# A change to a kernel

A Trainium2 kernel in Tile. Each change is traced through the code before it is run; then its result is given, and at the end why.

## The inputs

From the reference program:

~~~python
D_MODEL = 1024
BATCH = 1
SEQ = 512
DEPTH = 2
GRID_W = 64
D_MIX = D_MODEL
N_ATT_HEADS = 8
HEAD_DIM = 64
D_ATT = N_ATT_HEADS * HEAD_DIM
D_LRU = D_MIX - D_ATT
N_LRU_BLOCKS = 8
LRU_BLOCK = D_LRU // N_LRU_BLOCKS
WIN_H_MAX = 8
WIN_W = 16
CONV_LRU = 4
LRU_PAD = (2, 1)
LRU_C = 8.0
D_FF = 3 * D_MODEL
CONV_FFN = 3
D_IN = 3 * D_ATT + 2 * D_LRU
EPS = 1e-6
kernel_name = "hymba_natten_rglru_convffn_encoder"
_drawn_inputs = setup_inputs
def setup_inputs(seed: int = 0) -> dict:
    key = jax.random.key(seed)
    ks = jax.random.split(key, 20)
    f32 = jnp.float32
    nrm = lambda k, shape, s: jax.random.normal(k, shape, f32) * s
    a_c = jax.random.uniform(ks[8], (DEPTH, 2, D_LRU), f32, 0.9, 0.999)
    a0 = a_c ** (1.0 / LRU_C)
    lru_lam = jnp.log(a0) - jnp.log1p(-a0)
    return {
        "x": nrm(ks[0], (BATCH, SEQ, D_MODEL), 1.0),
        "g_mix": 1.0 + nrm(ks[1], (DEPTH, D_MODEL), 0.02),
        "w_in": nrm(ks[2], (DEPTH, D_MODEL, D_IN), D_MODEL ** -0.5),
        "rel_bias": nrm(ks[3], (DEPTH, N_ATT_HEADS, 2 * WIN_H_MAX - 1, 2 * WIN_W - 1), 0.5),
        "conv_lru_w": nrm(ks[4], (DEPTH, CONV_LRU, D_LRU), CONV_LRU ** -0.5),
        "conv_lru_b": nrm(ks[5], (DEPTH, D_LRU), 0.01),
        "lru_w": nrm(ks[6], (DEPTH, 2, 2, N_LRU_BLOCKS, LRU_BLOCK, LRU_BLOCK), LRU_BLOCK ** -0.5),
        "lru_b": nrm(ks[7], (DEPTH, 2, 2, D_LRU), 0.1),
        "lru_lam": lru_lam,
        "g_att": 1.0 + nrm(ks[9], (DEPTH, D_ATT), 0.02),
        "g_rec": 1.0 + nrm(ks[10], (DEPTH, D_LRU), 0.02),
        "w_out": nrm(ks[11], (DEPTH, D_MIX, D_MODEL), (2.0 * D_MIX) ** -0.5),
        "g_ffn": 1.0 + nrm(ks[12], (DEPTH, D_MODEL), 0.02),
        "w_up": nrm(ks[13], (DEPTH, D_MODEL, 2 * D_FF), D_MODEL ** -0.5),
        "conv_ffn_w": nrm(ks[14], (DEPTH, CONV_FFN, D_FF), CONV_FFN ** -0.5),
        "conv_ffn_b": nrm(ks[15], (DEPTH, D_FF), 0.01),
        "w_down": nrm(ks[16], (DEPTH, D_FF, D_MODEL), (2.0 * D_FF) ** -0.5),
        "g_final": 1.0 + nrm(ks[17], (D_MODEL,), 0.02),
    }
def setup_inputs(seed=0):
    import zlib
    import numpy as np
    out = dict(_drawn_inputs(seed))
    spreads = {}
    factors = {'g_att': 4.346, 'g_rec': 4.649, 'g_ffn': 4.16, 'conv_ffn_b': 8.0, 'g_final': 2.866}
    for name, (base, spread) in spreads.items():
        noise = np.random.default_rng([zlib.crc32(name.encode()), seed]).standard_normal(out[name].shape)
        drawn = base * np.exp(spread * noise) if base else spread * noise
        out[name] = __import__('jax').numpy.asarray(drawn.astype(out[name].dtype))
    for name, factor in factors.items():
        out[name] = (out[name] * factor).astype(out[name].dtype)
    return out
~~~

## The kernel

This version passes the check below.

~~~python
import math
from contextlib import ExitStack
import concourse.bass as bass
import concourse.tile as tile
from concourse import mybir
from concourse.masks import make_identity
from concourse._compat import with_exitstack
F32 = mybir.dt.float32
F32R = mybir.dt.float32r
AF = mybir.ActivationFunctionType
ALU = mybir.AluOpType
P = 128
D = 1024
T = 512
L = 2
H = 8
GW = 64
ROWS = T // GW
ND = D // P
DFF = 3 * D
NJ = DFF // P
DA = 512
NA = DA // P
EPS = 1e-6
MASKED = -1e30
HALF = NJ // 2
BLOCKS = [(0, 24, 0), (8, 32, 192), (24, 32, 192), (40, 24, 448)]
NBIAS = 640
def weight_plan():
    plan = []
    for l in range(L):
        def pairs(w, k0, nk, ms):
            for k in range(k0, k0 + nk, 2):
                plan.append((w, l, [(k + a, m) for a in range(2) for m in ms]))
        def column(w, m):
            plan.append((w, l, [(k, m) for k in range(8)]))
        pairs("w_in", 0, 8, [12, 13, 14, 15])
        for i in range(4):
            column("w_in", i)
            column("w_in", 4 + i)
            if i < 2:
                plan.append(("gate", l, [(2 * i + a, dg) for a in range(2) for dg in range(4)]))
        for i in range(8, 12):
            column("w_in", i)
        for i in range(16, 20):
            column("w_in", i)
        pairs("w_out", 0, 8, [0, 1, 2, 3])
        for m in range(4, 8):
            column("w_out", m)
        for hf in range(2):
            j0 = hf * HALF
            for j in range(j0, j0 + HALF):
                if j == 0:
                    pairs("w_up", 0, 8, [0, NJ, 1, NJ + 1])
                elif j > 1:
                    column("w_up", j)
                    column("w_up", NJ + j)
            pairs("w_down", j0, HALF, [0, 1, 2, 3])
            seq = [(j0 + k, m) for m in range(4, 8) for k in range(HALF)]
            for i in range(0, len(seq), 8):
                plan.append(("w_down", l, seq[i:i + 8]))
    return plan
COLS = {}
NCOLS = 0
for _l in range(L):
    for _n, _k in (("g_mix", 8), ("g_att", 4), ("g_rec", 4), ("g_ffn", 8), ("conv_lru_w", 16),
                   ("conv_lru_b", 4), ("conv_ffn_w", 72), ("conv_ffn_b", 24)):
        COLS[_n, _l] = NCOLS
        NCOLS += _k
for _n, _k in (("lru_b", 32), ("lru_lam", 16), ("g_final", 8)):
    COLS[_n] = NCOLS
    NCOLS += _k
@with_exitstack
def encoder(ctx: ExitStack, tc: tile.TileContext, x_d, w_d, cols_d, bias_d, out_d):
    nc = tc.nc
    plan = weight_plan()
    def pool(name, bufs, space=None):
        kw = {"space": space} if space is not None else {}
        return ctx.enter_context(tc.tile_pool(name=name, bufs=bufs, **kw))
    const = pool("const", 1)
    p_x = pool("p_x", 1)
    p_xg = pool("p_xg", 16)
    p_h = pool("p_h", 24)
    p_fb = pool("p_fb", 4)
    p_w4 = pool("p_w4", 1)
    p_t = pool("p_t", 12)
    p_r = pool("p_r", 3)
    p_s = pool("p_s", 8)
    p_raw = pool("p_raw", 4)
    p_hi = pool("p_hi", 4)
    p_lo = pool("p_lo", 4)
    p_b = pool("p_b", 2)
    PS = bass.MemoryType.PSUM
    ps_mm = pool("ps_mm", 3, PS)
    ps_s = pool("ps_s", 2, PS)
    ps_pt = pool("ps_pt", 2, PS)
    ps_o = pool("ps_o", 1, PS)
    def big(pl, tag, name, dt=F32):
        return pl.tile([P, T], dt, tag=tag, name=name)
    def psum(pl, name):
        return pl.tile([P, T], F32, tag="ps", name=name)
    def group_banks(which, name):
        if which == 0:
            return [psum(pl, f"{name}{i}") for i, pl in enumerate((ps_s, ps_s, ps_pt, ps_pt))]
        return [psum(pl, f"{name}{i}") for i, pl in enumerate((ps_mm, ps_mm, ps_mm, ps_o))]
    def f32(ap):
        return ap.bitcast(F32)
    def urgent(i=1):
        return tc.high_priority(offset=150) if i else ExitStack()
    raws, halves = {}, {}
    state = {"load": 0, "split": 0, "use": 0}
    AHEAD_LOAD, AHEAD_SPLIT = 6, 3
    def load_to(n):
        while state["load"] < min(n, len(plan)):
            i = state["load"]
            raws[i] = p_raw.tile([P, 1024], F32, tag="raw", name=f"raw{i}")
            nc.sync.dma_start(raws[i], w_d[i])
            state["load"] += 1
    def split_to(n):
        while state["split"] < min(n, len(plan)):
            i = state["split"]
            load_to(i + 1)
            raw = raws.pop(i)
            hi = p_hi.tile([P, 1024], F32R, tag="hi", name=f"hi{i}")
            lo = p_lo.tile([P, 1024], F32R, tag="lo", name=f"lo{i}")
            with urgent(i):
                nc.scalar.activation(hi, raw, AF.Copy)
                nc.vector.tensor_tensor(out=lo, in0=raw, in1=f32(hi), op=ALU.subtract)
            halves[i] = (hi, lo)
            state["split"] += 1
    def chunk(w, l, first):
        i = state["use"]
        assert plan[i][0] == w and plan[i][1] == l and plan[i][2][0] == first, (plan[i], w, l, first)
        split_to(i + 1 + AHEAD_SPLIT)
        load_to(i + 1 + AHEAD_LOAD)
        state["use"] += 1
        return halves.pop(i)
    def blk(c, i):
        return c[0][:, i * P:(i + 1) * P], c[1][:, i * P:(i + 1) * P]
    def mm3(ps, a, b, start, stop):
        nc.tensor.matmul(ps, a[0], b[0], start=start, stop=False)
        nc.tensor.matmul(ps, a[0], b[1], start=False, stop=False)
        nc.tensor.matmul(ps, a[1], b[0], start=False, stop=stop)
    def gemm_group(banks, w, l, k0, nk, ms, rhs, before_last=None):
        for k in range(0, nk, 2):
            if k == nk - 2 and before_last:
                before_last()
            rs = [rhs(k + a) for a in range(2)]
            c = chunk(w, l, (k0 + k, ms[0]))
            for a in range(2):
                for i in range(4):
                    mm3(banks[i], blk(c, 4 * a + i), rs[a], k + a == 0, k + a == nk - 1)
    def gemm_column(ps, w, l, m, rhs):
        c = chunk(w, l, (0, m))
        for k in range(8):
            mm3(ps, blk(c, k), rhs[k], k == 0, k == 7)
    cols = const.tile([P, NCOLS], F32, name="cols")
    x = []
    for k in range(ND):
        x.append(p_x.tile([P, T], F32, tag=f"x{k}", name=f"x{k}"))
    nc.scalar.dma_start(cols, cols_d)
    for k in range(ND):
        nc.sync.dma_start(x[k], x_d[k])
        if k % 2 == 0:
            load_to(k // 2 + 1)
    def col(name, i, l=None):
        o = COLS[name if l is None else (name, l)] + i
        return cols[:, o:o + 1]
    ones = const.tile([P, P], F32, name="ones")
    nc.gpsimd.memset(ones, 1.0)
    eps = const.tile([P, 1], F32, name="eps")
    nc.gpsimd.memset(eps, EPS)
    expo = const.tile([P, 4], F32, name="expo")
    nc.gpsimd.memset(expo, -0.5)
    ident = const.tile([P, P], F32, name="ident")
    make_identity(nc, ident)
    NL = 16
    lam = cols[:, COLS["lru_lam"]:COLS["lru_lam"] + NL]
    sp = const.tile([P, NL], F32, name="sp")
    spn = const.tile([P, NL], F32, name="spn")
    half_b = const.tile([P, 32], F32, name="half_b")
    def prepare_decay():
        e = const.tile([P, NL], F32, name="sp_e")
        s = const.tile([P, NL], F32, name="sp_s")
        s2 = const.tile([P, NL], F32, name="sp_s2")
        q = const.tile([P, NL], F32, name="sp_q")
        y = const.tile([P, NL], F32, name="sp_y")
        nc.vector.tensor_scalar(out=y, in0=lam, scalar1=-1.0, scalar2=None, op0=ALU.mult)
        nc.vector.tensor_tensor(out=s, in0=y, in1=lam, op=ALU.max)
        nc.scalar.activation(e, s, AF.Exp, scale=-1.0)
        nc.vector.tensor_scalar(out=s2, in0=e, scalar1=2.0, scalar2=None, op0=ALU.add)
        nc.vector.reciprocal(q, s2)
        nc.vector.tensor_tensor(out=s, in0=e, in1=q, op=ALU.mult)
        nc.vector.tensor_tensor(out=s2, in0=s, in1=s, op=ALU.mult)
        nc.vector.tensor_scalar(out=q, in0=s2, scalar1=1.0 / 17, scalar2=1.0 / 15, op0=ALU.mult, op1=ALU.add)
        for n in (13, 11, 9, 7, 5, 3, 1):
            nc.vector.tensor_tensor(out=q, in0=q, in1=s2, op=ALU.mult)
            nc.vector.tensor_scalar(out=q, in0=q, scalar1=1.0 / n, scalar2=None, op0=ALU.add)
        nc.vector.scalar_tensor_tensor(out=s, in0=s, scalar=2.0, in1=q, op0=ALU.mult, op1=ALU.mult)
        nc.vector.scalar_tensor_tensor(out=s, in0=y, scalar=0.0, in1=s, op0=ALU.max, op1=ALU.add)
        nc.vector.tensor_scalar(out=sp, in0=s, scalar1=4.0, scalar2=None, op0=ALU.mult)
        nc.vector.tensor_scalar(out=spn, in0=s, scalar1=-4.0, scalar2=None, op0=ALU.mult)
        nc.vector.tensor_scalar(out=half_b, in0=cols[:, COLS["lru_b"]:COLS["lru_b"] + 32],
                                scalar1=0.5, scalar2=None, op0=ALU.mult)
    def scaled_split(pl, tag, src, g, name):
        hi = big(pl, tag, name + "h", F32R)
        lo = big(pl, tag, name + "l", F32R)
        nc.scalar.activation(hi, src, AF.Copy, scale=g)
        nc.vector.scalar_tensor_tensor(out=lo, in0=src, scalar=g, in1=f32(hi), op0=ALU.mult, op1=ALU.subtract)
        return hi, lo
    def plain_split(pl, tag, src, name):
        hi = big(pl, tag, name + "h", F32R)
        lo = big(pl, tag, name + "l", F32R)
        nc.scalar.activation(hi, src, AF.Copy)
        nc.vector.tensor_tensor(out=lo, in0=src, in1=f32(hi), op=ALU.subtract)
        return hi, lo
    class Stats:
        def __init__(self, name):
            self.name = name
            self.acc = None
        def add(self, src):
            if self.acc is None:
                self.acc = big(p_r, "acc", self.name + "_acc")
                nc.scalar.activation(self.acc, src, AF.Square)
            else:
                sq = big(p_t, "t", self.name + "_sq")
                nc.scalar.activation(sq, src, AF.Square)
                nc.vector.tensor_tensor(out=self.acc, in0=self.acc, in1=sq, op=ALU.add)
        def columns(self, n):
            ps = psum(ps_mm, self.name + "_cps")
            for s in range(4):
                nc.tensor.matmul(ps[:, s:s + 1], self.acc[:, s * P:(s + 1) * P], ones[:, 0:1], start=True, stop=True)
            self.ms = p_s.tile([P, 4], F32, tag="ms", name=self.name + "_ms")
            nc.vector.tensor_scalar(out=self.ms, in0=ps[:, 0:4], scalar1=1.0 / n, scalar2=EPS,
                                    op0=ALU.mult, op1=ALU.add)
            self.r = p_s.tile([P, 4], F32, tag="rr", name=self.name + "_r")
            nc.gpsimd.tensor_tensor(out=self.r, in0=self.ms, in1=expo, op=ALU.pow)
            return self.r
        def rows(self, c):
            dg = big(p_t, "t", self.name + "_dg")
            for s in range(4):
                nc.vector.tensor_scalar(out=dg[:, s * P:(s + 1) * P], in0=ident, scalar1=c[:, s:s + 1], scalar2=None,
                                        op0=ALU.mult)
            ps = psum(ps_mm, self.name + "_rps")
            nc.tensor.matmul(ps, ones, dg, start=True, stop=True)
            r = big(p_r, "rb", self.name + "_rb")
            nc.scalar.activation(r, ps, AF.Copy)
            return r
        def rb(self, n):
            return self.rows(self.columns(n))
    def by_column(ap):
        return ap.rearrange("p (c r) -> p r c", r=ROWS)
    def by_row(ap):
        return ap.rearrange("p (r c) -> p r c", r=ROWS)
    class Scaled:
        def __init__(self, which, l):
            self.which, self.l = which, l
            self.st = Stats(f"{which}{l}")
            self.parts = {}
        def split(self, k):
            if k not in self.parts:
                self.parts[k] = scaled_split(p_xg, "xg", x[k], col(self.which, k, self.l),
                                             f"xg_{self.which}{self.l}_{k}")
            return self.parts[k]
        def ready(self, k):
            self.split(k)
            self.st.add(x[k])
    def layer(l, xn):
        xr_ps = group_banks(0, f"xr{l}_")
        rb = None
        def mix_norm():
            nonlocal rb
            if l == 0:
                for k in range(ND):
                    xn.ready(k)
            rb = xn.st.rb(D)
        gemm_group(xr_ps, "w_in", l, 0, 8, [12, 13, 14, 15], xn.split, mix_norm)
        xg = [xn.split(k) for k in range(ND)]
        if l == 0:
            prepare_decay()
        xc, xcs = [], []
        for t in range(4):
            xr = big(p_t, "t", f"xrs{l}_{t}")
            nc.vector.tensor_tensor(out=xr, in0=xr_ps[t], in1=rb, op=ALU.mult)
            c = big(p_h, "h", f"xc{l}_{t}")
            w = [col("conv_lru_w", 4 * k + t, l) for k in range(4)]
            nc.vector.tensor_scalar(out=c, in0=xr, scalar1=w[2], scalar2=col("conv_lru_b", t, l),
                                    op0=ALU.mult, op1=ALU.add)
            for dst, src, k in (((2, T), (0, T - 2), 0), ((1, T), (0, T - 1), 1), ((0, T - 1), (1, T), 3)):
                nc.vector.scalar_tensor_tensor(out=c[:, dst[0]:dst[1]], in0=xr[:, src[0]:src[1]], scalar=w[k],
                                               in1=c[:, dst[0]:dst[1]], op0=ALU.mult, op1=ALU.add)
            xc.append(c)
            xcs.append(plain_split(p_h, "h", c, f"xcs{l}_{t}"))
        fb = [None] * 4
        def lru_gates(t0, c):
            work = []
            four = p_w4.tile([P, 4 * T], F32, tag="w4", name=f"w4{l}{t0}")
            for t in (t0, t0 + 1):
                for d in range(2):
                    th_g = []
                    for g in range(2):
                        ps = psum(ps_mm, f"gp{l}{t}{d}{g}")
                        mm3(ps, blk(c, 4 * (t - t0) + 2 * d + g), xcs[t], True, True)
                        o = big(p_t, "t", f"gt{l}{t}{d}{g}") if g else four[:, len(work) * T:(len(work) + 1) * T]
                        i = ((l * 2 + d) * 2 + g) * 4 + t
                        nc.scalar.activation(o, ps, AF.Tanh, scale=0.5, bias=half_b[:, i:i + 1])
                        th_g.append(o)
                    tr, ti = th_g
                    i = (l * 2 + d) * 4 + t
                    a = big(p_t, "t", f"a{l}{t}{d}")
                    nc.scalar.activation(a, tr, AF.Exp, scale=spn[:, i:i + 1], bias=spn[:, i:i + 1])
                    nc.scalar.activation(tr, tr, AF.Tanh, scale=sp[:, i:i + 1], bias=sp[:, i:i + 1])
                    a2 = big(p_t, "t", f"a2{l}{t}{d}")
                    nc.scalar.activation(a2, a, AF.Square)
                    nc.vector.scalar_tensor_tensor(out=tr, in0=a2, scalar=1.0, in1=tr, op0=ALU.add, op1=ALU.mult)
                    nc.vector.scalar_tensor_tensor(out=ti, in0=ti, scalar=1.0, in1=xc[t], op0=ALU.add, op1=ALU.mult)
                    work.append((t, d, a, tr, ti))
            nc.scalar.activation(four, four, AF.Sqrt, scale=0.25)
            for t, d, a, w, ti in work:
                nc.vector.tensor_tensor(out=ti, in0=ti, in1=w, op=ALU.mult)
                if d == 0:
                    fb[t] = big(p_fb, "fb", f"fb{l}{t}")
                    nc.vector.tensor_tensor_scan(out=fb[t], data0=a, data1=ti, initial=0.0,
                                                 op0=ALU.mult, op1=ALU.add)
                else:
                    nc.vector.tensor_tensor_scan(out=w[:, ::-1], data0=a[:, ::-1], data1=ti[:, ::-1], initial=0.0,
                                                 op0=ALU.mult, op1=ALU.add)
                    nc.vector.tensor_tensor(out=fb[t], in0=fb[t], in1=w, op=ALU.add)
        q, k_ = [], []
        for i in range(4):
            for m, dst, nm in ((i, q, "q"), (4 + i, k_, "k")):
                ps = psum(ps_s if m < 4 else ps_pt, f"{nm}ps{l}{i}")
                gemm_column(ps, "w_in", l, m, xg)
                o = big(p_h, "h", f"{nm}{l}{i}")
                with urgent():
                    nc.vector.scalar_tensor_tensor(out=by_column(o), in0=by_row(ps), scalar=0.125 if m < 4 else 1.0,
                                                   in1=by_row(rb), op0=ALU.mult, op1=ALU.mult)
                dst.append(o)
            if i < 2:
                c = chunk("gate", l, (2 * i, 0))
                lru_gates(2 * i, c)
        vt = []
        for i in range(4):
            ps = psum(ps_s if i % 2 else ps_pt, f"vps{l}{i}")
            gemm_column(ps, "w_in", l, 8 + i, xg)
            o = big(p_h, "h", f"vt{l}{i}")
            with urgent():
                for src, dst, n in ((0, 8, 56), (56, 0, 8)):
                    nc.vector.tensor_tensor(out=by_column(o)[:, :, dst:dst + n], in0=by_row(ps)[:, :, src:src + n],
                                            in1=by_row(rb)[:, :, src:src + n], op=ALU.mult)
            vt.append(o)
        v, ve = [], []
        for s in range(4):
            ps = psum(ps_s if s % 2 else ps_pt, f"vtp{l}{s}")
            for i in range(4):
                nc.tensor.transpose(ps[:, i * P:(i + 1) * P], vt[i][:, s * P:(s + 1) * P], ident)
            if s:
                o = big(p_h, "h", f"v{l}{s}")
                nc.scalar.activation(o, ps, AF.Copy)
                v.append(o)
            else:
                for g in (1, 0):
                    o = big(p_h, "h", f"ve{l}{g}")
                    nc.vector.tensor_copy(o[0:64], ps[64 * g:64 * g + 64])
                    ve.append(o)
        rec_stats = Stats(f"rec{l}")
        att_stats = Stats(f"att{l}")
        recs = [None] * 4
        atts = [None] * 4
        def gate_tile(t):
            ps = psum(ps_mm, f"gate{l}{t}")
            gemm_column(ps, "w_in", l, 16 + t, xg)
            z = big(p_t, "t", f"z{l}{t}")
            nc.vector.tensor_tensor(out=z, in0=ps, in1=rb, op=ALU.mult)
            s = big(p_t, "t", f"zs{l}{t}")
            nc.scalar.activation(s, z, AF.Square)
            nc.vector.tensor_scalar(out=s, in0=s, scalar1=0.044715, scalar2=1.0, op0=ALU.mult, op1=ALU.add)
            nc.vector.tensor_tensor(out=s, in0=s, in1=z, op=ALU.mult)
            nc.scalar.activation(s, s, AF.Tanh, scale=math.sqrt(2.0 / math.pi))
            nc.vector.scalar_tensor_tensor(out=z, in0=s, scalar=1.0, in1=z, op0=ALU.add, op1=ALU.mult)
            nc.vector.scalar_tensor_tensor(out=fb[t], in0=fb[t], scalar=0.5, in1=z, op0=ALU.mult, op1=ALU.mult)
            rec_stats.add(fb[t])
        def finish_rec():
            f = p_s.tile([P, 4], F32, tag="f", name=f"f{l}")
            nc.vector.tensor_tensor(out=f, in0=att_stats.ms, in1=att_stats.r, op=ALU.mult)
            nc.vector.tensor_tensor(out=f, in0=f, in1=rec_stats.r, op=ALU.mult)
            rr = rec_stats.rows(f)
            for t in range(4):
                nc.vector.scalar_tensor_tensor(out=fb[t], in0=fb[t], scalar=col("g_rec", t, l), in1=rr,
                                               op0=ALU.mult, op1=ALU.mult)
                recs[t] = plain_split(p_xg, "xg", fb[t], f"rec{l}{t}")
        o_ps = [None]
        def scores(h):
            p0 = 64 * (h % 2)
            bt = p_b.tile([P, NBIAS], F32, tag="bias", name=f"bias{l}{h}")
            nc.sync.dma_start(bt, bias_d[l, h])
            qt = q[h // 2][p0:p0 + 64, :]
            kt = k_[h // 2][p0:p0 + 64, :]
            pr = [None] * 4
            mx = p_s.tile([P, 4], F32, tag="mx", name=f"mx{l}{h}")
            sm = p_s.tile([P, 4], F32, tag="sm", name=f"sm{l}{h}")
            for pair in ((1, 2), (0, 3)):
                ps = psum(ps_s, f"s{l}{h}{pair[0]}")
                st_ = big(p_t, "t", f"p{l}{h}{pair[0]}")
                for n, b in enumerate(pair):
                    kc0, w, bo = BLOCKS[b]
                    nk = ROWS * w
                    reg = ps[:, n * 256:n * 256 + nk]
                    nc.tensor.matmul(reg, qt[:, b * P:(b + 1) * P], kt[:, ROWS * kc0:ROWS * (kc0 + w)],
                                     start=True, stop=True)
                    s = st_[:, n * 256:n * 256 + nk]
                    nc.vector.tensor_tensor_reduce(out=s, in0=reg, in1=bt[:, bo:bo + nk], scale=1.0, scalar=-3e38,
                                                   op0=ALU.add, op1=ALU.max, accum_out=mx[:, b:b + 1])
                    pr[b] = s
            nc.vector.tensor_scalar(out=mx, in0=mx, scalar1=-1.0, scalar2=None, op0=ALU.mult)
            for b in (1, 2, 0, 3):
                nc.scalar.activation(pr[b], pr[b], AF.Exp, bias=mx[:, b:b + 1], accum_out=sm[:, b:b + 1])
            nc.vector.reciprocal(sm, sm)
            for b in (1, 2, 0, 3):
                nc.vector.tensor_scalar(out=pr[b], in0=pr[b], scalar1=sm[:, b:b + 1], scalar2=None, op0=ALU.mult)
            return pr
        def values(h, pr):
            p0 = 64 * (h % 2)
            ch = slice(64 * h, 64 * h + 64)
            pt1 = psum(ps_pt, f"pt1{l}{h}")
            for n, (b, c0) in enumerate(((1, 0), (1, 16), (2, 0), (2, 16))):
                nc.tensor.transpose(pt1[:, n * P:(n + 1) * P], pr[b][:, 8 * c0:8 * c0 + P], ident)
            t1 = big(p_t, "t", f"pt1s{l}{h}")
            nc.scalar.activation(t1, pt1, AF.Copy)
            pt2 = psum(ps_pt, f"pt2{l}{h}")
            for n, (b, c0, w) in enumerate(((0, 8, 16), (3, 0, 16), (0, 0, 8), (3, 16, 8))):
                nc.tensor.transpose(pt2[:8 * w, n * P:(n + 1) * P], pr[b][:, 8 * c0:8 * (c0 + w)], ident)
            t2 = big(p_t, "t", f"pt2s{l}{h}")
            nc.vector.tensor_copy(t2[:, 0:256], pt2[:, 0:256])
            nc.scalar.activation(t2[0:64, 256:512], pt2[0:64, 256:512], AF.Copy)
            if h % 2 == 0:
                o_ps[0] = psum(ps_o, f"o{l}{h}")
            o = o_ps[0]
            def pv(b, terms):
                for n, (vt, pt) in enumerate(terms):
                    nc.tensor.matmul(o[p0:p0 + 64, b * P:(b + 1) * P], vt, pt, start=n == 0, stop=n == 1)
            pv(1, ((v[0][:, ch], t1[:, 0:P]), (v[1][:, ch], t1[:, P:2 * P])))
            pv(2, ((v[1][:, ch], t1[:, 2 * P:3 * P]), (v[2][:, ch], t1[:, 3 * P:4 * P])))
            pv(0, ((v[0][:, ch], t2[:, 0:P]), (ve[0][0:64, ch], t2[0:64, 2 * P:3 * P])))
            pv(3, ((v[2][:, ch], t2[:, P:2 * P]), (ve[1][0:64, ch], t2[0:64, 3 * P:4 * P])))
            if h % 2:
                i = h // 2
                hi = big(p_h, "h", f"atth{l}{i}", F32R)
                lo = big(p_h, "h", f"attl{l}{i}", F32R)
                g = col("g_att", i, l)
                at = big(p_t, "t", f"att{l}{i}")
                nc.vector.tensor_copy(by_row(at), by_column(o))
                nc.scalar.activation(hi, at, AF.Copy, scale=g)
                nc.vector.scalar_tensor_tensor(out=lo, in0=at, scalar=g, in1=f32(hi), op0=ALU.mult, op1=ALU.subtract)
                atts[i] = (hi, lo)
                att_stats.add(at)
        pr = {0: scores(0)}
        gate_tile(0)
        pr[1] = scores(1)
        for h in range(H):
            if h + 2 < H:
                pr[h + 2] = scores(h + 2)
            values(h, pr.pop(h))
            if h < 3:
                gate_tile(h + 1)
            if h == 4:
                rec_stats.columns(DA)
        ra = None
        def att_norm():
            nonlocal ra
            att_stats.columns(DA)
            finish_rec()
            ra = att_stats.rows(att_stats.r)
        def add_scaled(m, ps, r, nm):
            u = big(p_t, "t", nm)
            nc.vector.tensor_tensor(out=u, in0=ps, in1=r, op=ALU.mult)
            nc.vector.tensor_tensor(out=x[m], in0=x[m], in1=u, op=ALU.add)
        banks = group_banks(0, f"oa{l}")
        for k in range(0, 8, 2):
            if k == 2:
                att_norm()
            rs = atts if k < 4 else recs
            c = chunk("w_out", l, (k, 0))
            for a in range(2):
                for i in range(4):
                    mm3(banks[i], blk(c, 4 * a + i), rs[(k + a) % 4], k + a == 0, k + a == 7)
        xn2 = Scaled("g_ffn", l)
        for m in range(4):
            add_scaled(m, banks[m], ra, f"oas{l}{m}")
            xn2.ready(m)
        for m in range(4, 8):
            ps = psum(ps_mm, f"ob{l}{m}")
            gemm_column(ps, "w_out", l, m, atts + recs)
            add_scaled(m, ps, ra, f"oas{l}{m}")
            xn2.ready(m)
        rbf = [None]
        hs = {}
        def mlp_tile(j, pa, pl_):
            ua = big(p_t, "t", f"ua{l}{j}")
            nc.vector.tensor_tensor(out=ua, in0=pa, in1=rbf[0], op=ALU.mult)
            c = big(p_t, "t", f"uc{l}{j}")
            w = [col("conv_ffn_w", NJ * k + j, l) for k in range(3)]
            nc.vector.tensor_scalar(out=c, in0=ua, scalar1=w[1], scalar2=None, op0=ALU.mult)
            nc.vector.scalar_tensor_tensor(out=c[:, 1:], in0=ua[:, :T - 1], scalar=w[0], in1=c[:, 1:],
                                           op0=ALU.mult, op1=ALU.add)
            nc.vector.scalar_tensor_tensor(out=c[:, :T - 1], in0=ua[:, 1:], scalar=w[2], in1=c[:, :T - 1],
                                           op0=ALU.mult, op1=ALU.add)
            nc.scalar.activation(c, c, AF.Gelu_apprx_tanh, bias=col("conv_ffn_b", j, l))
            nc.vector.tensor_tensor(out=c, in0=pl_, in1=c, op=ALU.mult)
            hs[j] = plain_split(p_h, "h", c, f"h{l}_{j}")
        def ffn_norm():
            rbf[0] = xn2.st.rb(D)
        xn_next = Scaled("g_mix", l + 1)
        for hf in range(2):
            j0 = hf * HALF
            for j in range(j0, j0 + HALF):
                if j == 0:
                    banks = group_banks(0, f"up{l}")
                    gemm_group(banks, "w_up", l, 0, 8, [0, NJ, 1, NJ + 1], xn2.split, ffn_norm)
                    xg2 = [xn2.split(k) for k in range(ND)]
                    mlp_tile(0, banks[0], banks[1])
                    mlp_tile(1, banks[2], banks[3])
                elif j > 1:
                    pa = psum(ps_mm, f"pa{l}{j}")
                    gemm_column(pa, "w_up", l, j, xg2)
                    pl_ = psum(ps_s if j % 2 else ps_pt, f"pl{l}{j}")
                    gemm_column(pl_, "w_up", l, NJ + j, xg2)
                    mlp_tile(j, pa, pl_)
            def summed(m, ps):
                add_scaled(m, ps, rbf[0], f"dns{l}{hf}{m}")
                if hf == 1:
                    if l + 1 < L:
                        xn_next.ready(m)
                    else:
                        xn_next.st.add(x[m])
            banks = group_banks(0, f"dn{l}{hf}")
            gemm_group(banks, "w_down", l, j0, HALF, [0, 1, 2, 3], lambda k: hs[j0 + k])
            for m in range(4):
                summed(m, banks[m])
            n = 0
            for m in range(4, 8):
                ps = psum(ps_mm, f"dn{l}{hf}{m}")
                for k in range(HALF):
                    if n % 8 == 0:
                        c = chunk("w_down", l, (j0 + k, m))
                    mm3(ps, blk(c, n % 8), hs[j0 + k], k == 0, k == HALF - 1)
                    n += 1
                summed(m, ps)
        return xn_next
    xn = Scaled("g_mix", 0)
    for l in range(L):
        xn = layer(l, xn)
    rf = xn.st.rb(D)
    for k in range(ND):
        o = big(p_t, "t", f"out{k}")
        nc.vector.scalar_tensor_tensor(out=o, in0=x[k], scalar=col("g_final", k), in1=rf, op0=ALU.mult, op1=ALU.mult)
        (nc.sync if k % 2 else nc.scalar).dma_start(out_d[k], o)
def lay_out(inputs):
    import numpy as np
    a = {k: np.asarray(v) for k, v in inputs.items()}
    x_t = np.ascontiguousarray(a["x"][0].T).reshape(ND, P, T)
    blocks = {}
    for n in ("w_in", "w_out", "w_up", "w_down"):
        w = a[n]
        blocks[n] = w.reshape(L, w.shape[1] // P, P, w.shape[2] // P, P).transpose(0, 1, 3, 2, 4)
    gate = np.zeros((L, 4, 4, P, P), np.float32)
    for s in range(2):
        for d in range(2):
            for g in range(2):
                gate[:, :, 2 * d + g, 64 * s:64 * s + 64, 64 * s:64 * s + 64] = a["lru_w"][:, d, g, s::2]
    blocks["gate"] = gate
    plan = weight_plan()
    w_s = np.empty((len(plan), P, 8, P), np.float32)
    for i, (n, l, bs) in enumerate(plan):
        for b, (k, m) in enumerate(bs):
            w_s[i, :, b] = blocks[n][l, k, m]
    w_s = w_s.reshape(len(plan), P, 8 * P)
    cols = np.zeros((P, NCOLS), np.float32)
    def put(o, v):
        v = v.reshape(-1, P)
        cols[:, o:o + v.shape[0]] = v.T
    for l in range(L):
        for n in ("g_mix", "g_att", "g_rec", "g_ffn", "conv_lru_w", "conv_lru_b", "conv_ffn_w", "conv_ffn_b"):
            put(COLS[n, l], a[n][l])
    for n in ("lru_b", "lru_lam", "g_final"):
        put(COLS[n], a[n])
    rel = a["rel_bias"]
    bias = np.full((L, H, 16, ROWS, NBIAS), MASKED, np.float32)
    for q0, (kc0, w, bo) in ((0, BLOCKS[0]), (16, BLOCKS[1]), (48, BLOCKS[3])):
        part = bias[..., bo:bo + ROWS * w].reshape(L, H, 16, ROWS, w, ROWS)
        for qr in range(ROWS):
            for c in range(16):
                qc = q0 + c
                s = min(max(qc - 8, 0), GW - 16)
                win = rel[:, :, 7 - qr:15 - qr, s - qc + 15:s - qc + 31]
                part[:, :, c, qr, s - kc0:s - kc0 + 16, :] = win.transpose(0, 1, 3, 2)
        bias[..., bo:bo + ROWS * w] = part.reshape(L, H, 16, ROWS, ROWS * w)
    bias = bias.reshape(L, H, P, NBIAS)
    return {"in_x": x_t, "in_w": w_s, "in_cols": cols, "in_bias": bias}
def kernel(**inputs):
    import numpy as np
    import concourse.bacc as bacc
    from concourse.bass_utils import run_bass_kernel_spmd
    nc = bacc.Bacc("TRN2", target_bir_lowering=False, num_devices=1)
    arrays = lay_out(inputs)
    args = [nc.dram_tensor(n, v.shape, mybir.dt.from_np(v.dtype), kind="ExternalInput").ap()
            for n, v in arrays.items()]
    args.append(nc.dram_tensor("out_y", (ND, P, T), F32, kind="ExternalOutput").ap())
    with tile.TileContext(nc) as tc:
        encoder(tc, *args)
    r = run_bass_kernel_spmd(nc, [arrays], core_ids=[0])
    y = r.results[0]["out_y"].reshape(D, T)
    return np.ascontiguousarray(y.T).reshape(1, T, D)
~~~

## The check

Each version is built for the chip and then run in the instruction-level simulator with its race detector on. The run must end, and the outputs must be finite and agree with the reference within bounds. A version can fail by a data race, a semaphore race, a deadlock, NaN or inf, wrong values, a read of memory that it has not written, or a refusal by the build. The simulator fills memory that was never written with NaN and refuses most reads of bytes that still belong to an earlier tile. Tile gives a tile its slot at its first write; tiles of one tag take their slots in the order in which the code first writes them, while other ready work may be reordered; a deadlock over slots is found when the kernel is built. The race detector takes semaphore waits and drains, with what follows from them, as order. Queue order serves between TensorE's matmuls and transposes, except in the row-tile case below; on another engine it does not order a compute instruction's write after an earlier compute instruction's read, whatever the distance. It also counts as data races, when nothing orders them, two engines on one PSUM bank and 32-partition quadrant, reads included; two matmuls from different row tiles of one tiling mode into one bank and quadrant; and two Pool instructions in which different Q7 cores both read or both write the same 16 partitions, the cores being counted from each operand's start partition. A wait on an engine's compute instruction covers its earlier compute instructions. Most reads of SBUF or PSUM bytes last written under another tensor's name are refused, padding included.

## Change 1, to the kernel above

~~~diff
--- before.py
+++ after.py
@@ -26,6 +26,7 @@
 HALF = NJ // 2
 BLOCKS = [(0, 24, 0), (8, 32, 192), (24, 32, 192), (40, 24, 448)]
 NBIAS = 640
+MIX_ORDER = (8, 16, 9, 17, 18, 10, 19, 11)
 def weight_plan():
     plan = []
     for l in range(L):
@@ -40,9 +41,7 @@
             column("w_in", 4 + i)
             if i < 2:
                 plan.append(("gate", l, [(2 * i + a, dg) for a in range(2) for dg in range(4)]))
-        for i in range(8, 12):
-            column("w_in", i)
-        for i in range(16, 20):
+        for i in MIX_ORDER:
             column("w_in", i)
         pairs("w_out", 0, 8, [0, 1, 2, 3])
         for m in range(4, 8):
@@ -217,7 +216,7 @@
     class Stats:
         def __init__(self, name):
             self.name = name
-            self.acc = None
+            self.acc = self.ms = self.r = None
         def add(self, src):
             if self.acc is None:
                 self.acc = big(p_r, "acc", self.name + "_acc")
@@ -339,30 +338,20 @@
             if i < 2:
                 c = chunk("gate", l, (2 * i, 0))
                 lru_gates(2 * i, c)
-        vt = []
-        for i in range(4):
-            ps = psum(ps_s if i % 2 else ps_pt, f"vps{l}{i}")
+        v = [None] * 4
+        def value_tile(i):
+            ps = psum(ps_mm, f"vps{l}{i}")
             gemm_column(ps, "w_in", l, 8 + i, xg)
             o = big(p_h, "h", f"vt{l}{i}")
             with urgent():
                 for src, dst, n in ((0, 8, 56), (56, 0, 8)):
                     nc.vector.tensor_tensor(out=by_column(o)[:, :, dst:dst + n], in0=by_row(ps)[:, :, src:src + n],
                                             in1=by_row(rb)[:, :, src:src + n], op=ALU.mult)
-            vt.append(o)
-        v, ve = [], []
-        for s in range(4):
-            ps = psum(ps_s if s % 2 else ps_pt, f"vtp{l}{s}")
-            for i in range(4):
-                nc.tensor.transpose(ps[:, i * P:(i + 1) * P], vt[i][:, s * P:(s + 1) * P], ident)
-            if s:
-                o = big(p_h, "h", f"v{l}{s}")
-                nc.scalar.activation(o, ps, AF.Copy)
-                v.append(o)
-            else:
-                for g in (1, 0):
-                    o = big(p_h, "h", f"ve{l}{g}")
-                    nc.vector.tensor_copy(o[0:64], ps[64 * g:64 * g + 64])
-                    ve.append(o)
+            tp = psum(ps_mm, f"vtp{l}{i}")
+            for s in range(4):
+                nc.tensor.transpose(tp[:, s * P:(s + 1) * P], o[:, s * P:(s + 1) * P], ident)
+            v[i] = big(p_h, "h", f"v{l}{i}")
+            nc.scalar.activation(v[i], tp, AF.Copy)
         rec_stats = Stats(f"rec{l}")
         att_stats = Stats(f"att{l}")
         recs = [None] * 4
@@ -408,6 +397,10 @@
                     reg = ps[:, n * 256:n * 256 + nk]
                     nc.tensor.matmul(reg, qt[:, b * P:(b + 1) * P], kt[:, ROWS * kc0:ROWS * (kc0 + w)],
                                      start=True, stop=True)
+                for n, b in enumerate(pair):
+                    kc0, w, bo = BLOCKS[b]
+                    nk = ROWS * w
+                    reg = ps[:, n * 256:n * 256 + nk]
                     s = st_[:, n * 256:n * 256 + nk]
                     nc.vector.tensor_tensor_reduce(out=s, in0=reg, in1=bt[:, bo:bo + nk], scale=1.0, scalar=-3e38,
                                                    op0=ALU.add, op1=ALU.max, accum_out=mx[:, b:b + 1])
@@ -421,7 +414,7 @@
             return pr
         def values(h, pr):
             p0 = 64 * (h % 2)
-            ch = slice(64 * h, 64 * h + 64)
+            vh = [v[h // 2][:, s * P + p0:s * P + p0 + 64] for s in range(4)]
             pt1 = psum(ps_pt, f"pt1{l}{h}")
             for n, (b, c0) in enumerate(((1, 0), (1, 16), (2, 0), (2, 16))):
                 nc.tensor.transpose(pt1[:, n * P:(n + 1) * P], pr[b][:, 8 * c0:8 * c0 + P], ident)
@@ -432,17 +425,18 @@
                 nc.tensor.transpose(pt2[:8 * w, n * P:(n + 1) * P], pr[b][:, 8 * c0:8 * (c0 + w)], ident)
             t2 = big(p_t, "t", f"pt2s{l}{h}")
             nc.vector.tensor_copy(t2[:, 0:256], pt2[:, 0:256])
-            nc.scalar.activation(t2[0:64, 256:512], pt2[0:64, 256:512], AF.Copy)
+            nc.scalar.activation(t2[0:64, 256:384], pt2[0:64, 384:512], AF.Copy)
+            nc.scalar.activation(t2[64:128, 256:384], pt2[0:64, 256:384], AF.Copy)
             if h % 2 == 0:
                 o_ps[0] = psum(ps_o, f"o{l}{h}")
             o = o_ps[0]
             def pv(b, terms):
                 for n, (vt, pt) in enumerate(terms):
                     nc.tensor.matmul(o[p0:p0 + 64, b * P:(b + 1) * P], vt, pt, start=n == 0, stop=n == 1)
-            pv(1, ((v[0][:, ch], t1[:, 0:P]), (v[1][:, ch], t1[:, P:2 * P])))
-            pv(2, ((v[1][:, ch], t1[:, 2 * P:3 * P]), (v[2][:, ch], t1[:, 3 * P:4 * P])))
-            pv(0, ((v[0][:, ch], t2[:, 0:P]), (ve[0][0:64, ch], t2[0:64, 2 * P:3 * P])))
-            pv(3, ((v[2][:, ch], t2[:, P:2 * P]), (ve[1][0:64, ch], t2[0:64, 3 * P:4 * P])))
+            pv(1, ((vh[1], t1[:, 0:P]), (vh[2], t1[:, P:2 * P])))
+            pv(2, ((vh[2], t1[:, 2 * P:3 * P]), (vh[3], t1[:, 3 * P:4 * P])))
+            pv(0, ((vh[0][64:128], t2[64:128, 2 * P:3 * P]), (vh[1], t2[:, 0:P])))
+            pv(3, ((vh[3], t2[:, P:2 * P]), (vh[0][0:64], t2[0:64, 2 * P:3 * P])))
             if h % 2:
                 i = h // 2
                 hi = big(p_h, "h", f"atth{l}{i}", F32R)
@@ -454,17 +448,21 @@
                 nc.vector.scalar_tensor_tensor(out=lo, in0=at, scalar=g, in1=f32(hi), op0=ALU.mult, op1=ALU.subtract)
                 atts[i] = (hi, lo)
                 att_stats.add(at)
-        pr = {0: scores(0)}
-        gate_tile(0)
-        pr[1] = scores(1)
+        order = list(MIX_ORDER)
+        def filler():
+            if order:
+                i = order.pop(0)
+                value_tile(i - 8) if i < 16 else gate_tile(i - 16)
+                if 19 not in order and rec_stats.r is None:
+                    rec_stats.columns(DA)
+        pr = {0: scores(0), 1: scores(1)}
+        filler()
+        filler()
         for h in range(H):
             if h + 2 < H:
                 pr[h + 2] = scores(h + 2)
             values(h, pr.pop(h))
-            if h < 3:
-                gate_tile(h + 1)
-            if h == 4:
-                rec_stats.columns(DA)
+            filler()
         ra = None
         def att_norm():
             nonlocal ra
~~~

### Trace

1. The hunks in order.
- `MIX_ORDER` is new; `weight_plan` lists columns 8,16,9,17,18,10,19,11 of `w_in`.
- `Stats` gains `ms`, `r` = None.
- `value_tile(i)`: gemm into a `ps_mm` tile, `vt` in tag "h", four transposes into `tp` (`ps_mm`), copy to `v[i]` (tag "h"). The `ve` tiles go.
- `scores`: both matmuls of a pair now come before both reduces (`ps_s`).
- `values`: `vh` slices of `v[h // 2]`; two ScalarE copies from `pt2` into `t2`, one shifted to partitions 64:128; `pv` operands change, `pv(0)` begins with a 64-row matmul at partition 64 (`ps_o`).
- `filler()` interleaves value and gate tiles with the heads and calls `rec_stats.columns`.

2. Plan against use. Filler calls: two before the loop, one after each `values(h)`. Pops: 8, 16, then 9 after h=0, 17 after h=1, 18 after h=2, 10 after h=3, 19 after h=4, 11 after h=5; h=6,7 find `order` empty. `chunk` is called in the same order as the plan, so the assertion holds. All eight columns are consumed before `w_out`.

3. Is `v[h // 2]` written before its first read? v[0] before h=0; v[1] after h=0, needed at h=2; v[2] after h=3, needed at h=4; v[3] after h=5, needed at h=6. Each is covered in full by `activation(v[i], tp, AF.Copy)`, and `tp` by four 128-column transposes. `rec_stats.columns` fires when 19 leaves `order`, after gate tiles 0,1,2,3 have all been added; at pop 11 `r` is set and it does not repeat.

4. Layout. Old `v[s-1]` held key block s with channel 64h on the free axis. New `v[i][:, s*P + c]` holds key block s, channel 128i + c, so `vh[s]` is key block s for head h. Old v[0], v[1], v[2] become vh[1], vh[2], vh[3], as `pv(1)`, `pv(2)` use them. Old `ve[0]` (g=1) was partitions 64:128 of block 0, paired with `pt2` columns 256:384 (b=0, c0=0). New: `vh[0][64:128]` with `t2[64:128, 256:384]`, copied from `pt2[0:64, 256:384]`. Old `ve[1]` was partitions 0:64, paired with columns 384:512; new `t2[0:64, 256:384]` comes from `pt2[0:64, 384:512]`. The arithmetic matches, and every `t2` byte read is written.

5. Operands. In `pv(0)` both inputs start at partition 64, so the row position agrees. The ScalarE copy reads PSUM partitions 0:64 and writes SBUF 64:128; the Trainium skill does not say whether ScalarE may shift partitions, so a build refusal remains a small open possibility. The VectorE and ScalarE reads of `pt2` are two engines on one tile, which Tile serializes per bank.

6. Written-bits in `o`. For h even, quadrants 0-1: `pv(1)`, `pv(2)`, `pv(0)`, `pv(3)` each open with start and close before the next opens. Clearing bits leaves earlier columns' data. For h odd the quadrants are 2-3. Values survive, provided the order holds.

7. Slots. Tag "h" has 24. Before attention: xc 4, xcs 8, q/k 8 = 20; xc and xcs are released after `lru_gates`, which needs nothing later. During attention: q/k 8, vt 1, v 4, atts 8 = 21 at most. `ps_mm` (3): vps, tp, gate, `_cps`, each released by a consumer already traced. Tag "t" (12): before h=0, scores 0 and 1 hold 4, gate adds z, s, and later sq; in the loop pr holds 6, plus t1, t2, at, sq = 10; in filler 4 + 3. No slot waits on later code. In `scores`, the two matmuls share a row position p0 and write disjoint columns, then the reduces read; one cross-engine wait fewer, with the read still after both writes.

8. Row tiles into `o`, one bank of `ps_o`. Sequence for h=0, all output partitions 0:64 (M=64):
- `pv(1)`, `pv(2)`: four matmuls, K=128, row 0.
- `pv(0)` n=0: K=64, rows 64:128, columns 0:128.
- `pv(0)` n=1: K=128.
- `pv(3)` n=0: K=128.
- `pv(3)` n=1: K=64, rows 0:64, columns 384:512.
The two K=64, M=64 matmuls have one tiling mode, different row tiles (64 and 0), and write the same bank and quadrants 0-1. In the old code both 64-row matmuls used `ve[..][0:64]` and `t2[0:64]`, row tile 0. The Trainium skill, "PSUM — Partial Sum Buffer", states that different row tiles may not access one bank at the same time and that software must synchronize them; disjoint columns do not help.

9. What orders them? Tile gives two TensorE instructions queue order only, and the check does not accept queue order across row tiles of one tiling mode in one bank and quadrant. A semaphore wait would be needed that follows from the completion of `pv(0)` n=0. Waits between the two: `pv(0)` n=1 and `pv(3)` n=0 read `t2[:, 0:256]` from the VectorE copy, which depends on the `pt2` transposes, earlier than all `pv`. `pv(3)` n=1 reads `t2[0:64, 256:384]` from the first ScalarE copy, which also depends only on those transposes and the VectorE copy; it precedes the second ScalarE copy that `pv(0)` n=0 already waited for. No engine reads `o` until h is odd and all `pv` are done, so no wait runs through `pv(0)` n=0. The two K=128 matmuls placed between them are of another tiling mode and carry only queue order. Whether the detector lets such an intervening matmul order the pair is not stated; by the printed rule, which counts only waits and drains, the pair is unordered.

10. Other row-tile pairs. Scores of head h and h+1 use rows 0 and 64 but different `ps_s` tiles, with slot reuse gated by the reduces. For h=1 the same pair of step 8 recurs on quadrants 2-3; across h=0 and h=1 the quadrants differ. The pattern repeats for all eight heads in both layers.

11. Weighing. Plan, layout, slots and written-bits close. The shifted ScalarE copy is a possible refusal without support in any stated rule. The two 64-row matmuls from row tiles 64 and 0 into `o` lack any ordering wait on every schedule, first in layer 0, head 0. The remaining doubt is the pair of full-height matmuls between them. The forecast is a data race on the `ps_o` bank.

Verdict before the run: it fails with a data race (chance of passing: 27 in 100).

### Result

The version failed with a data race.

~~~text
PsumBankConflict: PSUM bank conflict (core 0): PE WRITE(o00_1060) and the earlier PE WRITE(o00_1060) both use PSUM bank 7, partitions 0-31, and nothing orders them: the earlier instruction is PE instruction #447 and engine PE is only synchronized with PE instructions through #441. PSUM collision: two Tensor Engine matmuls from different row tiles (stationary operands at SBUF partitions 64 and 0, tiling mode 64x64) write the same PSUM bank quadrant (partitions 0-63 and 0-63) without ordering. The PE array runs different row tiles of one tiling mode concurrently; on trn2 this is NRT error 1004 (PSUM_COLLISION) at 4 or more fp32 columns per matmul and silently wrong sums at 1-2 columns.
Prior Instruction I-1065 :  PE Matmult wait:S[Activation_49]>=104 out=[dt.float32@o00_1060_set:[[512, 64], [1, 128]]] in=[dt.float32@pt2s00_1056_set+33024:[[512, 64], [1, 128]], dt.float32@v00_974_set+32768:[[512, 64], [1, 64]]] start_tensor_calc=True stop_tensor_calc=False tile_size=(64, 64) tile_position=(64, 0) 
Current Instruction I-1068 :  PE Matmult out=[dt.float32@o00_1060_set+384:[[512, 64], [1, 128]]] in=[dt.float32@pt2s00_1056_set+256:[[512, 64], [1, 128]], dt.float32@v00_974_set:[[512, 64], [1, 64]]] start_tensor_calc=False stop_tensor_calc=True tile_size=(64, 64) tile_position=(0, 0) 
~~~

## Trying a fix

Steps 8 and 9 found this fault: instruction I-1065 is the first `pv(0)` matmul, tile_position (64, 0), and I-1068 the second of `pv(3)`, at (0, 0), both in `o00_1060`. A repair must give them one row tile; zero-padded full-height operands keep `v` unsplit.

~~~diff
--- before.py
+++ after.py
@@ -426,5 +426,7 @@
             t2 = big(p_t, "t", f"pt2s{l}{h}")
             nc.vector.tensor_copy(t2[:, 0:256], pt2[:, 0:256])
-            nc.scalar.activation(t2[0:64, 256:384], pt2[0:64, 384:512], AF.Copy)
+            nc.vector.memset(t2[0:64, 256:384], 0.0)
+            nc.vector.memset(t2[64:128, 384:512], 0.0)
+            nc.scalar.activation(t2[0:64, 384:512], pt2[0:64, 384:512], AF.Copy)
             nc.scalar.activation(t2[64:128, 256:384], pt2[0:64, 256:384], AF.Copy)
             if h % 2 == 0:
@@ -436,6 +438,6 @@
             pv(1, ((vh[1], t1[:, 0:P]), (vh[2], t1[:, P:2 * P])))
             pv(2, ((vh[2], t1[:, 2 * P:3 * P]), (vh[3], t1[:, 3 * P:4 * P])))
-            pv(0, ((vh[0][64:128], t2[64:128, 2 * P:3 * P]), (vh[1], t2[:, 0:P])))
-            pv(3, ((vh[3], t2[:, P:2 * P]), (vh[0][0:64], t2[0:64, 2 * P:3 * P])))
+            pv(0, ((vh[0], t2[:, 2 * P:3 * P]), (vh[1], t2[:, 0:P])))
+            pv(3, ((vh[3], t2[:, P:2 * P]), (vh[0], t2[:, 3 * P:4 * P])))
             if h % 2:
                 i = h // 2
~~~

Every `pv` matmul now contracts over 128 partitions, so none uses a 64-row tile. The two copies and two memsets fill all of `t2[:, 256:512]`, and the zeros remove the unwanted half of `vh[0]` from each sum. No slot or PSUM bank is added. The memsets stay off Pool, whose cores would be counted from partition 64. What remains is a fault later in the run that the first stop hid, which looks unlikely. Chance of passing: 86 in 100.

The patched version passed the check.

The run confirms that the build accepts the operands and that no later fault was hidden; the patched version was not run on a chip. The patch cures the fault and keeps `MIX_ORDER`, `filler` and the single `v[i]`. It gives up the 64-row contractions and adds two VectorE memsets per head. "A repair must give them one row tile" is too strong: a semaphore wait after the first matmul's completion would also order the pair.

## Why change 1 failed

The rule comes from the check and from the Trainium skill, "PSUM — Partial Sum Buffer": two row tiles of one tiling mode may not write one bank and quadrant unordered. Before the change, both 64-row matmuls read from partition 0 through the `ve` tiles, so they shared a row tile and queue order served. On a chip, an overlap at 128 columns would raise error 1004.

The trace in hindsight. The forecast was right, and by the real cause. Steps 8 and 9, which decide the case, hold.

The results settle both doubts of step 11 for the check: the build accepted the shifted ScalarE copy of step 5, which the patched version keeps, and the two full-height matmuls did not count as order. The runs settle neither for the chip.

The count "one cross-engine wait fewer" in step 7 is borne out by no printed message and is too low: the second matmul no longer waits for the first reduce, and one wait on the second matmul now serves both reduces; the verdict did not need it. The message agrees with "it precedes the second ScalarE copy" in step 9, since I-1068 carries no wait. "On every schedule" in step 11 claims more than was traced: other TensorE work placed between the two matmuls could bring a wait that covers the first, because a wait on an engine's compute instruction covers its earlier compute instructions. The message shows that the schedule that was built had no such wait. The trace named no second fault, and the patched version showed none.

To carry over. When a change adds a matmul operand with fewer than 128 rows, or moves the start partition of one, list all matmuls of that tile size that write the same PSUM bank and quadrant, and compare their start partitions. If they differ, look for a semaphore wait or a drain that puts the second after the completion of the first; disjoint columns and full-height matmuls in between did not satisfy the check.
